# A change to a kernel

A Trainium2 kernel in Tile for eight cores. Each change is traced through the code before it is run; then its result is given, and at the end why.

## The inputs

From the reference program:

~~~python
D_MODEL = 1024
BATCH = 1
SEQ = 512
DEPTH = 1
N_Q_HEADS = 16
N_KV_HEADS = 2
HEAD_DIM = 64
Q_PER_KV = N_Q_HEADS // N_KV_HEADS
WINDOW = 128
BLOCK = 128
ROPE_THETA = 500000.0
ROPE_DIM = HEAD_DIM // 4
ATTN_W = N_Q_HEADS * HEAD_DIM
KV_W = N_KV_HEADS * HEAD_DIM
CONV_CH = D_MODEL
CONV_WIDTH = 31
D_FF = 2816
PLE_DIM = 256
EPS = 1e-6
NEG_INF = -1e30
SPLIT_SIZES = (ATTN_W, KV_W, KV_W, 2 * CONV_CH, 2 * D_MODEL)
D_IN = sum(SPLIT_SIZES)
kernel_name = "hybrid_swa_sink_conformer_conv_macaron_ple"
_drawn_inputs = setup_float32
def setup_float32(seed: int = 0) -> dict:
    key = jax.random.key(0)
    ks = jax.random.split(key, 32)
    def nrm(k, shape, scale):
        return jax.random.normal(k, shape, jnp.float32) * scale
    def gain(k, shape):
        return 1.0 + 0.05 * jax.random.normal(k, shape, jnp.float32)
    L = DEPTH
    return {
        "x": nrm(ks[0], (BATCH, SEQ, D_MODEL), 1.0),
        "p": nrm(ks[1], (DEPTH, BATCH, SEQ, PLE_DIM), 1.0),
        "ffn1_norm": gain(ks[2], (L, D_MODEL)),
        "ffn1_wgu": nrm(ks[3], (L, D_MODEL, 2 * D_FF), D_MODEL ** -0.5),
        "ffn1_wdown": nrm(ks[4], (L, D_FF, D_MODEL), D_FF ** -0.5),
        "mix_norm": gain(ks[5], (L, D_MODEL)),
        "w_in": nrm(ks[6], (L, D_MODEL, D_IN), D_MODEL ** -0.5),
        "q_norm": gain(ks[7], (L, HEAD_DIM)),
        "k_norm": gain(ks[8], (L, HEAD_DIM)),
        "sinks": nrm(ks[9], (L, N_Q_HEADS), 0.5),
        "attn_proj": nrm(ks[10], (L, ATTN_W, D_MODEL), ATTN_W ** -0.5),
        "dw_w": nrm(ks[11], (L, CONV_WIDTH, CONV_CH), CONV_WIDTH ** -0.5),
        "dw_b": nrm(ks[12], (L, CONV_CH), 0.02),
        "conv_ln_g": gain(ks[13], (L, CONV_CH)),
        "conv_ln_b": nrm(ks[14], (L, CONV_CH), 0.02),
        "conv_proj": nrm(ks[15], (L, CONV_CH, D_MODEL), CONV_CH ** -0.5),
        "w_out": nrm(ks[16], (L, D_MODEL, D_MODEL), D_MODEL ** -0.5),
        "ffn2_norm": gain(ks[17], (L, D_MODEL)),
        "ffn2_wgu": nrm(ks[18], (L, D_MODEL, 2 * D_FF), D_MODEL ** -0.5),
        "ffn2_wdown": nrm(ks[19], (L, D_FF, D_MODEL), D_FF ** -0.5),
        "ple_proj": nrm(ks[20], (L, PLE_DIM, D_MODEL), PLE_DIM ** -0.5),
        "ple_norm": gain(ks[21], (L, D_MODEL)),
        "ple_gate_norm": gain(ks[22], (L, D_MODEL)),
        "ple_gate_w": nrm(ks[23], (L, D_MODEL, D_MODEL), D_MODEL ** -0.5),
    }
def setup_float32(seed=0):
    import zlib
    import numpy as np
    out = dict(_drawn_inputs(seed))
    spreads = {}
    factors = {'ffn1_norm': 2.785,
     'mix_norm': 2.999,
     'q_norm': 8.0,
     'k_norm': 8.0,
     'sinks': 59.437,
     'dw_b': 4.876,
     'conv_ln_g': 3.26,
     'conv_ln_b': 8.0,
     'ffn2_norm': 3.318,
     'ple_gate_norm': 53.808,
     'ple_norm': 8.0}
    for name, (base, spread) in spreads.items():
        noise = np.random.default_rng([zlib.crc32(name.encode()), seed]).standard_normal(out[name].shape)
        drawn = base * np.exp(spread * noise) if base else spread * noise
        out[name] = __import__('jax').numpy.asarray(drawn.astype(out[name].dtype))
    for name, factor in factors.items():
        out[name] = (out[name] * factor).astype(out[name].dtype)
    return out
def setup_inputs():
    return {k: jnp.asarray(v).astype(jnp.bfloat16) for k, v in setup_float32(0).items()}
~~~

## The kernel

This version passes the check below. Parts that the changes do not touch are left out, as marked.

~~~python
import ml_dtypes
import numpy as np
import concourse.bass as bass
from concourse import mybir
BF = mybir.dt.bfloat16
F32 = mybir.dt.float32
FH = mybir.dt.float16
I32 = mybir.dt.int32
AF = mybir.ActivationFunctionType
OP = mybir.AluOpType
AX = mybir.AxisListType
NCORE = 8
S = 512
D = 1024
KB = 8
FF = 2816
FS = FF // NCORE
MB = [128, 128, 96]
NCH = 2
# ... lines 20 to 25 stand in the diff
        "ffn1_wdown": (None, AW, None),
        "ffn2_wdown": (None, AW, None),
        "dw_w": (None, None, AW),
        "dw_b": (None, AW),
        "sinks": (None, AW),
    }
def _consts():
    q = np.arange(128)[:, None]
    kj = np.arange(256)[None, :]
    delta = q + 128 - kj
    valid = (delta >= 0) & (delta < 128)
    mask = np.where(valid, 0.0, -1e30)
    mask0 = np.where(valid & (kj >= 128), 0.0, -1e30)
# ... lines 39 to 45 left out
def kernel(tc, ins, outs):
    nc = tc.nc
    out = outs[0]
    V, A, P, T = nc.vector, nc.scalar, nc.gpsimd, nc.tensor
    cb_np, cs_np = _consts()
    cb_d = nc.inline_tensor(cb_np, name="cst_b")
    cs_d = nc.inline_tensor(cs_np, name="cst_f")
    with (
        tc.sbuf_pool(name="wts", bufs=1) as W,
        tc.sbuf_pool(name="act", bufs=1) as X,
        tc.sbuf_pool(name="tmp", bufs=1) as Y,
        tc.psum_pool(name="pmm", bufs=4) as PM,
        tc.psum_pool(name="psm", bufs=1) as PS,
        tc.psum_pool(name="ptr", bufs=2) as PT,
    ):
        def rx(name, shape, dt=FH):
            return [X.tile(shape, dt, name=f"{name}{h}") for h in range(NCH)]
        r1 = rx("r1_", [128, NCORE, KB * TS])
        g1 = rx("g1_", [128, NCORE, KB * TS])
# ... lines 65 to 73 stand in the diff
                inc = cc.remote_dma_broadcast_einops(dst[:], src[:], remote_sem=sem, **kw)
                cc.wait_inc(sem, inc, acquire=[dst[:]])
            def a2a(dst, src):
                exch(dst, src, rearrange="R p S f -> S p R f")
            def ag(dst, src):
                exch(dst, src, repeat="R p f -> S p R f")
            cb = W.tile([128, 640], BF, name="cb")
            cs = W.tile([128, 4, 2, 16], F32, name="cs")
            vecs = W.tile([80, 128], BF, name="vecs")
            g3b = W.tile([128, 3, 64], BF, name="g3b")
            snk = W.tile([128, 2], BF, name="snk")
# ... lines 85 to 91 stand in the diff
            wmx = W.tile([128, KB, 768], BF, name="wmx")
            wap = W.tile([128, KB, D], BF, name="wap")
            wcp = W.tile([128, KB, D], BF, name="wcp")
            wou = W.tile([128, KB, D], BF, name="wou")
            wgu2 = wgu1
            wd2 = wd1
            wpp = W.tile([128, 2, D], BF, name="wpp")
            wgt = xw
            warm = W.tile([128, 1], F32, name="warm")
            V.memset(warm[:], 0.0)
            A.activation(warm[:], warm[:], AF.Tanh)
# ... lines 103 to 108 stand in the diff
                sy.dma_start(out=xs[:, t, :], in_=xr[:, t, :])
            pid = sy.partition_id()
            nrow = 0
            vrow = {}
            for nm, n in (("dw_b", 1), ("mix_norm", 8), ("ffn2_norm", 8), ("ple_gate_norm", 8),
                          ("ple_norm", 8), ("conv_ln_g", 8), ("conv_ln_b", 8)):
                P.dma_start(out=vecs[nrow:nrow + n, :], in_=ins[nm][0, :].rearrange("(k p) -> k p", p=128))
                vrow[nm] = nrow
                nrow += n
            vec_rows = nrow
            dww = W.tile([31, 128], BF, name="dww")
            P.dma_start(out=dww[:], in_=ins["dw_w"][0, :, :])
            P.dma_start(out=cb[:, 128:640], in_=cb_d[:, 128:640])
            P.dma_start(out=cs[:].rearrange("p a b c -> p (a b c)"), in_=cs_d[:, :])
            for i, nm in enumerate(("q_norm", "q_norm", "k_norm")):
                P.dma_start(out=g3b[:, i, :], in_=ins[nm][0, :].partition_broadcast(128))
            P.dma_start(out=snk[:], in_=ins["sinks"][0, :].partition_broadcast(128))
            def hold(dma, ins_after):
                if ins_after is not None:
# ... lines 128 to 130 left out
            def load_gu(wt, src, after=None):
                v = src[0].rearrange("(k p) f -> p k f", p=128)
                for half in range(2):
                    for o in range(2):
                        hold(sy.dma_start(
                            out=wt[:, 4 * half:4 * half + 4, o * FS:(o + 1) * FS],
                            in_=v[:, 4 * half:4 * half + 4, bass.ds(pid * FS + o * FF, FS)]), after)
            def load_dn(wt, src, after=None):
                hold(sy.dma_start(out=wt[:, 0:2, :], in_=src[0, 0:256, :].rearrange("(i p) f -> p i f", p=128)), after)
# ... lines 140 to 162 left out
            identh = W.tile([128, 128], FH, name="identh")
# ... lines 164 to 190 left out
            def vec(nm):
                return vt[:, vrow[nm]:vrow[nm] + 8]
            def bc(v, n):
                return v.unsqueeze(2).to_broadcast([128, v.shape[1], n])
# ... lines 195 to 209 left out
            def rsq(ms, n, tag, fill=()):
                fill = iter(fill)
                def slot():
                    for f in fill:
                        f()
                        break
                y = Y.tile([128, n], F32, name="yy", tag="yy" + tag)
                a = Y.tile([128, n], F32, name="aa", tag="aa" + tag)
                t = Y.tile([128, n], F32, name="tt", tag="tt" + tag)
                V.tensor_scalar(y[:].bitcast(I32), ms.bitcast(I32), -0.5, float(0x5F3759DF), OP.mult, OP.add)
                slot()
                V.tensor_tensor(a[:], y[:], y[:], OP.mult)
                slot()
                V.tensor_tensor(t[:], a[:], ms, OP.mult)
                slot()
                V.tensor_scalar(a[:], t[:], 0.37524651, -1.25158828, OP.mult, OP.add)
                slot()
                V.tensor_tensor(a[:], a[:], t[:], OP.mult)
                for f in fill:
                    f()
                V.scalar_tensor_tensor(y[:], a[:], 1.87634259, y[:], OP.add, OP.mult)
                return y
            def addeps(ss, n, scale, tag):
                ms = Y.tile([128, n], F32, name="ms", tag="ms" + tag)
                V.tensor_scalar(ms[:], ss, scale, EPS, OP.mult, OP.add)
                return ms[:]
            def sumsq(sq, n):
                pn = PS.tile([128, n], F32, name="pn", tag="sm")
                T.matmul(pn[:], onef[:], epsf[:, 0:n], start=True, stop=False)
# ... lines 239 to 251 stand in the diff
                ss = Y.tile([128, 2], F32, name="ss", tag="ss")
                for i in range(2):
                    t = 2 * h + i
                    jk = Y.tile([128, D], BF, name="jk", tag="k2", bufs=4)
                    if i == 0:
                        A.activation(jk[:], xs[:, t, :], AF.Square, accum_out=ss[:, i:i + 1])
                    else:
                        V.scalar_tensor_tensor(jk[:], xs[:, t, :], 1.0, xs[:, t, :], OP.mult, OP.mult, accum_out=ss[:, i:i + 1])
                rs = rsq(addeps(ss[:], 2, 1.0 / D, "p"), 2, "p")
                for i in range(2):
                    t = 2 * h + i
                    xn = Y.tile([128, D], FH, name="xn", tag="k2", bufs=4)
                    V.tensor_scalar(xn[:], xs[:, t, :], rs[:, i:i + 1], None, OP.mult)
                    xnd[t] = xn
            def prepT(t):
                pt = PT.tile([128, KB, 128], FH, name="pt", tag="tr")
                for k in range(KB):
                    T.transpose(pt[:, k, :], xnd[t][:, 128 * k:128 * k + 128], identh[:])
                o = xnT[:, :, 128 * t:128 * t + 128]
                V.tensor_tensor(o[:, 0:5], pt[:, 0:5], bc(vt1[:, 0:5], 128), OP.mult)
                for k in range(5, 8):
                    A.activation(o[:, k], pt[:, k], AF.Copy, scale=vt1[:, k:k + 1])
            def prep_own():
                pt = PT.tile([128, KB, NCH * TS], BF, name="pto", tag="tr")
                for k in range(KB):
                    T.transpose(pt[:, k, :], xo[:, 128 * k:128 * k + 128], ident[0:NCH * TS, 0:NCH * TS])
                A.copy(xres[:].rearrange("p h k t -> p k h t"), pt[:].rearrange("p k (h t) -> p k h t", h=NCH))
            ats = {}
# ... lines 280 to 303 stand in the diff
                for f in range(0, KB, 2):
                    pd = PM.tile([128, 2, CT], F32, name="pd", tag="mm")
                    for j in range(2):
                        c = (f + j) * 128
                        for i, m in enumerate(MB):
                            T.matmul(pd[:, j, :], wd[0:m, i, c:c + 128], at[0:m, i, :], start=(i == 0), stop=(i == 2))
                    src = pd[:].rearrange("p j (r t) -> p j r t", t=TS)
                    if f == KB - 2:
                        V.tensor_copy(sv[:, f, :, :], src[:, 0])
                        A.copy(sv[:, f + 1, :, :], src[:, 1])
                    elif f % 4 == 0:
# ... lines 315 to 320 stand in the diff
                t2 = Y.tile([128, 2, KB * TS], FH, name="t2", tag="k1", bufs=5)
                t3 = Y.tile([128, KB * TS], F32, name="t3", tag="k1", bufs=5)
                xv = xres[:, h].rearrange("p k t -> p (k t)")
                return [lambda: V.tensor_tensor(t1[:], rcv[:, 0:4, :], rcv[:, 4:8, :], OP.add),
                        lambda: V.tensor_tensor(t2[:], t1[:, 0:2, :], t1[:, 2:4, :], OP.add),
                        lambda: V.tensor_tensor(t3[:], t2[:, 0, :], t2[:, 1, :], OP.add),
                        lambda: V.scalar_tensor_tensor(xv, t3[:], 0.25, xv, OP.mult, OP.add)]
            def fold(rcv, h):
                return [f() for f in folds(rcv, h)][0]
            def pfold(rcv, h):
                pf = PS.tile([128, KB * TS], F32, name="pf", tag="sm")
                for r in range(NCORE):
# ... lines 333 to 346 stand in the diff
                pq = PM.tile([128, 2, CT], F32, name="pq", tag="mm")
                for t in range(2):
# ... lines 349 to 354 stand in the diff
                ss = Y.tile([128, 6], F32, name="ssq", tag="ssq")
                V.tensor_reduce(ss[:].rearrange("p (a b) -> p a b", a=2), sq[:].rearrange("p a (b d) -> p a b d", d=64), AX.X, OP.add)
                zn = Y.tile([128, 2, 3, 64], F32, name="zn", tag="zn")
                V.tensor_tensor(zn[:].rearrange("p a b d -> p a (b d)"), pq[:, :, 0:192],
# ... lines 359 to 365 stand in the diff
                V.tensor_tensor(zf, zf, rs[:].unsqueeze(2).to_broadcast([128, 6, 64]), OP.mult)
                qk = Y.tile([128, 2, 4, 64], FH, name="qk", tag="k1", bufs=5)
                ra = Y.tile([128, 2, 3, 16], F32, name="ra", tag="ra")
                rb = Y.tile([128, 2, 3, 16], F32, name="rb", tag="rb")
                cst = cs[:, 2 * h:2 * h + 2]
                V.tensor_tensor(ra[:], zn[:, :, :, 0:16], cst[:, :, 0, :].unsqueeze(2).to_broadcast([128, 2, 3, 16]), OP.mult)
                for a_, b_ in ((0, 8), (8, 0)):
                    V.tensor_tensor(rb[:, :, :, a_:a_ + 8], zn[:, :, :, b_:b_ + 8],
                                    cst[:, :, 1, a_:a_ + 8].unsqueeze(2).to_broadcast([128, 2, 3, 8]), OP.mult)
                V.tensor_tensor(qk[:, :, 0:3, 0:16], ra[:], rb[:], OP.add)
                P.tensor_copy(qk[:, :, 0:3, 16:64], zn[:, :, :, 16:64])
                P.tensor_copy(qk[:, :, 3, :], qk[:, :, 2, :])
                st[h]["qk"] = qk
            def mixU(h):
                gv = st[h]["gv"]
                pu = PM.tile([128, 2, CT], F32, name="pu", tag="mm")
# ... lines 382 to 388 stand in the diff
                gv, mv = st[h]["gv"], st[h]["mv"]
                for o in range(2):
# ... lines 391 to 397 stand in the diff
            def mixT(h):
                qk = st[h]["qk"]
                pt = PT.tile([128, 4, 128], FH, name="pqk", tag="tr")
                for t in range(2):
                    T.transpose(pt[:, t, :], qk[:, t, 0:2, :].rearrange("p a d -> p (a d)"), identh[:])
                    T.transpose(pt[:, 2 + t, :], qk[:, t, 2:4, :].rearrange("p a d -> p (a d)"), identh[:])
                qT = Y.tile([128, 2, 128], FH, name="qT", tag="qT")
                V.tensor_copy(qT[:], pt[:, 0:2, :])
                c0 = 128 + CT * h
                for i in range(2):
                    A.copy(kT[i][64 * i:64 * i + 64, c0:c0 + CT].rearrange("p (t q) -> p t q", t=2), pt[64 * i:64 * i + 64, 2:4, :])
                st[h]["qT"] = qT
            def mixS(h):
                qT = st[h]["qT"]
                mx = Y.tile([128, 2, 2], F32, name="mx", tag="mx")
                nm = Y.tile([128, 2, 2], F32, name="nm", tag="nm")
                es = Y.tile([128, 2, 2], F32, name="es", tag="es")
                ls = Y.tile([128, 2, 2], F32, name="ls", tag="ls")
                pr = Y.tile([128, 4, 256], BF, name="pr", tag="k2", bufs=4)
                pss = []
                for hd in range(2):
                    ps = PM.tile([128, 2, 256], F32, name="ps", tag="mm")
                    pss.append(ps)
                    for n in range(2):
                        T.matmul(ps[:, n, :], ident, mask0 if (h == 0 and n == 0) else mask, start=True, stop=False)
                        T.matmul(ps[:, n, :], qT[:, n, :], kT[hd][:, (2 * h + n) * 128:(2 * h + n) * 128 + 256], start=False, stop=True)
                for hd in range(2):
                    V.tensor_reduce(mx[:, hd, :], pss[hd][:], AX.X, OP.max)
                    V.scalar_tensor_tensor(nm[:, hd, :], mx[:, hd, :], -1.0, nsnf[:, hd, :], OP.mult, OP.min)
                    V.tensor_tensor(es[:, hd, :], snf[:, hd, :], nm[:, hd, :], OP.add)
                    for n in range(2):
                        A.activation(pr[:, 2 * hd + n, :], pss[hd][:, n, :], AF.Exp, bias=nm[:, hd, n:n + 1], accum_out=ls[:, hd, n:n + 1])
                A.activation(es[:], es[:], AF.Exp)
                st[h].update(ls=ls, es=es)
                st[h]["pr"] = pr
            def conv(h, j0, j1):
                if j0 == 0:
                    st[h]["pc"] = PS.tile([128, CT], F32, name="pc", tag="pc", bufs=1)
                pc, mv = st[h]["pc"], st[h]["mv"]
                for j in range(j0, j1):
                    T.matmul(pc[:], diag[:, j, :], ub[:, CT * h + j:CT * h + j + CT], start=(j == 0), stop=(j == 30))
# ... lines 439 to 466 stand in the diff
                    for k in range(KB):
                        T.matmul(ps[:, f, :], w[:, k, 128 * f:128 * f + 128], rhs(k), start=(k == 0), stop=(k == KB - 1))
            def postA(h):
                d = st[h]
                m = d["m"] = mr[h][:].rearrange("p r (s t) -> p r s t", t=TS)
                pn = PS.tile([128, TS], F32, name="pmu", tag="sm")
                for k in range(KB):
                    mm = T.matmul(pn[:], rmean[:], m[:, k, 1, :], start=(k == 0), stop=(k == KB - 1))
                mu = Y.tile([128, TS], F32, name="mu", tag="mu")
                V.tensor_copy(mu[:], pn[:])
                yc = Y.tile([128, KB, TS], F32, name="yc", tag="k1", bufs=5)
                V.tensor_tensor(yc[:], m[:, :, 1, :], mu[:].unsqueeze(1).to_broadcast([128, KB, TS]), OP.subtract)
                sq = Y.tile([128, KB, TS], BF, name="sqy", tag="sqy")
                A.activation(sq[:], yc[:], AF.Square)
                yg = Y.tile([128, KB, TS], F32, name="yg", tag="k1", bufs=5)
                P.tensor_tensor(yg[:], yc[:], bc(vec("conv_ln_g"), TS), OP.mult)
                d.update(sq=sq, yg=yg)
                return mm
            def postB(h):
                d = st[h]
                d["pa"] = PM.tile([128, KB, TS], F32, name="pa", tag="mm")
                sqmm(d["pa"], wap, lambda k: d["m"][:, k, 0, :])
                m1 = d["m1"] = Y.tile([128, KB, TS], BF, name="m1", tag="m1")
                return lambda: V.tensor_tensor(m1[:], d["pa"][:], d["m"][:, :, 2, :], OP.mult)
            def postV(h, fill=()):
                d = st[h]
                yg = d["yg"]
                rs = rsq(sumsq(d["sq"], TS), TS, f"r{TS}", fill)
                V.tensor_tensor(yg[:], yg[:], rs[:].unsqueeze(1).to_broadcast([128, KB, TS]), OP.mult)
                V.tensor_tensor(yg[:], yg[:], bc(vec("conv_ln_b"), TS), OP.add)
                th = Y.tile([128, KB, TS], F32, name="thy", tag="k1", bufs=5)
                A.activation(th[:], yg[:], AF.Tanh, scale=0.5)
                sT = d["sT"] = Y.tile([128, KB, TS], BF, name="sT", tag="sT")
                V.scalar_tensor_tensor(sT[:], th[:], 1.0, yg[:], OP.add, OP.mult)
            def postC(h):
                d = st[h]
                pcv = PM.tile([128, KB, TS], F32, name="pcv", tag="mm")
                sqmm(pcv, wcp, lambda k: d["sT"][:, k, :])
                m2 = Y.tile([128, KB, TS], F32, name="m2", tag="k1", bufs=5)
                V.scalar_tensor_tensor(m2[:], pcv[:], 0.5, d["m"][:, :, 3, :], OP.mult, OP.mult)
                mg = d["mg"] = Y.tile([128, KB, TS], BF, name="mg", tag="mg")
                V.tensor_tensor(mg[:], d["m1"][:], m2[:], OP.add)
            def postX(h):
                px = PM.tile([128, KB, TS], F32, name="px", tag="mm")
# ... lines 511 to 635 stand in the diff
~~~

## The check

Each version is built for the chip and then run in the instruction-level simulator with its race detector on. The run must end, and the outputs must be finite and agree with the reference within bounds. A version can fail by a data race, a semaphore race, a deadlock, NaN or inf, wrong values, a read of memory that it has not written, or a refusal by the build. The simulator fills memory that was never written with NaN and refuses most reads of bytes that still belong to an earlier tile. Tile gives a tile its slot at its first write; tiles of one tag take their slots in the order in which the code first writes them, while other ready work may be reordered; a deadlock over slots is found when the kernel is built.

## Change 1, to the kernel above

~~~diff
--- before.py
+++ after.py
@@ -20,6 +20,7 @@
 CT = S // NCH
 TS = CT // NCORE
 EPS = 1e-6
+NWARM = 22
 AW = ("core_a", "core_b", "hbm")
 def input_shard_spec():
     return {
@@ -65,9 +66,10 @@
         mr = rx("mr_", [128, NCORE, 4 * TS], BF)
         g2 = rx("g2_", [128, NCORE, KB * TS])
         r2 = rx("r2_", [128, NCORE, KB * TS])
-        fr = rx("fr_", [128, NCORE, 256], BF)
-        shared = [t[:] for l in (r1, g1, mr, g2, r2, fr) for t in l]
-        with tc.collective(replica_groups=[list(range(NCORE))], shared_outs=shared, sems=6 * NCH) as cc:
+        frt = rx("fr_", [128, NCORE, 256], BF)
+        fr = [frt[i // 2][64 * (i % 2):64 * (i % 2) + 64, :, :] for i in range(2 * NCH)]
+        shared = [t[:] for l in (r1, g1, mr, g2, r2, frt) for t in l]
+        with tc.collective(replica_groups=[list(range(NCORE))], shared_outs=shared, sems=5 * NCH + 4) as cc:
             free_sems = list(cc.sems)
             def exch(dst, src, **kw):
                 sem = free_sems.pop(0)
@@ -85,7 +87,7 @@
             xw = X.tile([128, KB, D], BF, name="xw")
             xs = xw[:, 0:4, :]
             xnT = xw[:, 4:8, :].rearrange("p a (b s) -> p (a b) s", s=S).bitcast(FH)
-            xo = X.tile([NCH * TS, D], BF, name="xo")
+            xo = X.tile([NCH * TS, D], BF, name="xo", tag="xoer")
             pown = X.tile([NCH * TS, 256], BF, name="pown")
             wgu1 = W.tile([128, KB, 2 * FS], BF, name="wgu1")
             wd1 = W.tile([128, 3, D], BF, name="wd1")
@@ -103,6 +105,11 @@
             A.dma_start(out=cb[:, 0:128], in_=cb_d[:, 0:128])
             v1 = W.tile([8, 128], BF, name="v1")
             A.dma_start(out=v1[:], in_=ins["ffn1_norm"][0, :].rearrange("(k p) -> k p", p=128))
+            wz = W.tile([128, 256], BF, name="wz")
+            V.memset(wz[:], 0.0)
+            wp = PT.tile([128, 256], F32, name="wp", tag="tr")
+            for _ in range(NWARM):
+                T.matmul(wp[:], wz[:, 0:128], wz[:], start=True, stop=True)
             sy = nc.sync
             xr = ins["x"][0].rearrange("(t p) f -> p t f", p=128)
             for t in range(2):
@@ -239,13 +246,32 @@
                 for k in range(KB):
                     T.matmul(pn[:], ones[:], sq[:, k, :], start=False, stop=(k == KB - 1))
                 return pn[:]
-            def rms_T(xT, nm, n, outt, fill=()):
-                sq = Y.tile([128, KB, n], BF, name="sq", tag=f"sq{n}")
-                A.activation(sq[:], xT, AF.Square)
-                xg = Y.tile([128, KB, n], F32, name="xg", tag=f"xg{n}" if n != TS else "k1", bufs=1 if n != TS else 5)
-                P.tensor_tensor(xg[:], xT, bc(vec(nm), n), OP.mult)
-                rs = rsq(sumsq(sq, n), n, f"r{n}", fill)
-                V.tensor_tensor(outt, xg[:], rs[:].unsqueeze(1).to_broadcast([128, KB, n]), OP.mult)
+            class Norm:
+                def __init__(self, xT, nm, n):
+                    self.xT, self.nm, self.n = xT, nm, n
+                def sq(self, xg=None, eng=None):
+                    n = self.n
+                    self.q = Y.tile([128, KB, n], BF, name="sq", tag=f"sq{n}", bufs=2 if n == TS else 1)
+                    A.activation(self.q[:], self.xT, AF.Square)
+                    if xg is None:
+                        xg = Y.tile([128, KB, n], F32, name="xg", tag="k2" if n != TS else "k1", bufs=4 if n != TS else 5)
+                    self.xg = xg
+                    (eng or P).tensor_tensor(xg[:], self.xT, bc(vec(self.nm), n), OP.mult)
+                    return self
+                def mm(self):
+                    self.pn = sumsq(self.q, self.n)
+                    return self
+                def rs(self, fill=()):
+                    self.r = rsq(self.pn, self.n, f"r{self.n}", fill)
+                    self.rb = self.r[:].unsqueeze(1).to_broadcast([128, KB, self.n])
+                    return self
+                def out(self, outt):
+                    V.tensor_tensor(outt, self.xg[:], self.rb, OP.mult)
+                def ag(self, dst, fill=()):
+                    self.rs(fill)
+                    hs = Y.tile([128, KB * TS], FH, name="hs", tag="hs")
+                    self.out(hs[:].rearrange("p (t k) -> p k t", k=KB))
+                    ag(dst, hs)
             xres = X.tile([128, NCH, KB, TS], F32, name="xres")
             xnd = {}
             def prepN(h):
@@ -280,24 +306,28 @@
             firsts = {}
             def first_of(*key):
                 return firsts[key]
-            def gu(key, wgu, rhs, i, mid=None):
+            def gu(key, wgu, rhs, i, mid=None, defer=False):
                 if i == 0:
                     ats[key] = Y.tile([128, 3, CT], FH, name="at", tag="at", bufs=2)
                 at, m = ats[key], MB[i]
-                pg = PM.tile([128, 2, CT], F32, name="pg", tag="mm")
-                th = Y.tile([128, CT], F32, name="th", tag="th", bufs=2)
+                pgs = [PM.tile([128, CT], F32, name="pg", tag="mm") for _ in range(2)]
+                th = Y.tile([128, CT], F32, name="th", tag="th", bufs=3)
                 for o in range(2):
                     for k in range(KB):
                         c = o * FS + i * 128
-                        mm = T.matmul(pg[0:m, o, :], wgu[:, k, c:c + m], rhs(k), start=(k == 0), stop=(k == KB - 1))
+                        mm = T.matmul(pgs[o][0:m, :], wgu[:, k, c:c + m], rhs(k), start=(k == 0), stop=(k == KB - 1))
                         firsts.setdefault(key, mm)
                     if o == 0:
-                        A.activation(th[0:m, :], pg[0:m, 0, :], AF.Tanh, scale=0.5)
+                        A.activation(th[0:m, :], pgs[0][0:m, :], AF.Tanh, scale=0.5)
                         if mid is not None:
                             mid()
-                V.scalar_tensor_tensor(th[0:m, :], th[0:m, :], 1.0, pg[0:m, 0, :], OP.add, OP.mult)
-                V.tensor_tensor(at[0:m, i, :], th[0:m, :], pg[0:m, 1, :], OP.mult)
-            def down(key, wd, rcv):
+                post = [lambda: V.scalar_tensor_tensor(th[0:m, :], th[0:m, :], 1.0, pgs[0][0:m, :], OP.add, OP.mult),
+                        lambda: V.tensor_tensor(at[0:m, i, :], th[0:m, :], pgs[1][0:m, :], OP.mult)]
+                if defer:
+                    return post
+                for f in post:
+                    f()
+            def down(key, wd, rcv, fills={}):
                 at = ats[key]
                 snd = Y.tile([128, NCORE, KB * TS], FH, name="snd", tag="snd", bufs=2)
                 sv = snd[:].rearrange("p r (f t) -> p f r t", t=TS)
@@ -315,6 +345,8 @@
                         V.tensor_copy(sv[:, f:f + 2, :, :], src)
                     else:
                         A.copy(sv[:, f:f + 2, :, :], src)
+                    if f in fills:
+                        fills[f]()
                 a2a(rcv, snd)
             def folds(rcv, h):
                 t1 = Y.tile([128, 4, KB * TS], FH, name="t1", tag="k2", bufs=4)
@@ -333,14 +365,10 @@
                     T.matmul(pf[:], identh[:], rcv[:, r, :], start=(r == 0), stop=(r == NCORE - 1))
                 xv = xres[:, h].rearrange("p k t -> p (k t)")
                 V.scalar_tensor_tensor(xv, pf[:], 0.25, xv, OP.mult, OP.add)
-            def norm_ag(nm, h, dst, fill=()):
-                hs = Y.tile([128, KB * TS], FH, name="hs", tag="hs")
-                rms_T(xres[:, h], nm, TS, hs[:].rearrange("p (t k) -> p k t", k=KB), fill)
-                ag(dst, hs)
             def agv(g):
                 return g[:].rearrange("p r (t k) -> p k (r t)", k=KB)
             st = [dict() for _ in range(NCH)]
-            def mixA(h, fill=()):
+            def mixA0(h):
                 gv = agv(g1[h])
                 ms_ = Y.tile([128, NCORE, 4 * TS], BF, name="msn", tag="k2", bufs=4)
                 st[h].update(gv=gv, ms=ms_, mv=ms_[:].rearrange("p r (s t) -> p s r t", t=TS))
@@ -349,6 +377,10 @@
                     for k in range(KB):
                         mm = T.matmul(pq[:, t, :], gv[:, k, 128 * t:128 * t + 128], wmx[:, k, 0:256],
                                  start=(k == 0), stop=(k == KB - 1))
+                st[h]["pq"] = pq
+                return mm
+            def mixA1(h, fill=()):
+                pq = st[h]["pq"]
                 sq = Y.tile([128, 2, 192], F32, name="sqq", tag="sqq")
                 A.activation(sq[:], pq[:, :, 0:192], AF.Square)
                 A.copy(vs[:, 1 + 2 * h:3 + 2 * h, :], pq[:, :, 192:256])
@@ -359,7 +391,6 @@
                                 g3[:].rearrange("p b d -> p (b d)").unsqueeze(1).to_broadcast([128, 2, 192]), OP.mult)
                 ms = addeps(ss[:], 6, 1.0 / 64, "q")
                 st[h].update(zn=zn, rs=rsq(ms, 6, "q", fill))
-                return mm
             def mixB(h):
                 zn, rs = st[h]["zn"], st[h]["rs"]
                 zf = zn[:].rearrange("p a b d -> p (a b) d")
@@ -382,7 +413,10 @@
                 for o in range(2):
                     for k in range(KB):
                         T.matmul(pu[:, o, :], wmx[:, k, 256 + 128 * o:384 + 128 * o], gv[:, k, :], start=(k == 0), stop=(k == KB - 1))
-                th = Y.tile([128, CT], F32, name="thu", tag="th", bufs=2)
+                st[h]["pu"] = pu
+            def mixU1(h):
+                pu = st[h]["pu"]
+                th = Y.tile([128, CT], F32, name="thu", tag="th", bufs=3)
                 A.activation(th[:], pu[:, 1, :], AF.Tanh, scale=0.5)
                 V.scalar_tensor_tensor(ub[:, 30 + CT * h:30 + CT * h + CT], th[:], 1.0, pu[:, 0, :], OP.add, OP.mult)
             def mixG(h):
@@ -391,7 +425,7 @@
                     pg = PM.tile([128, CT], F32, name="pgt", tag="mm")
                     for k in range(KB):
                         T.matmul(pg[:], wmx[:, k, 512 + 128 * o:640 + 128 * o], gv[:, k, :], start=(k == 0), stop=(k == KB - 1))
-                    tg = Y.tile([128, CT], F32, name="tg", tag="th", bufs=2)
+                    tg = Y.tile([128, CT], F32, name="tg", tag="th", bufs=3)
                     A.activation(tg[:], pg[:], AF.Tanh, scale=0.5)
                     V.tensor_scalar(mv[:, 2 + o, :, :], tg[:].rearrange("p (r t) -> p r t", t=TS), 0.5, 0.5, OP.mult, OP.add)
                     yield
@@ -439,28 +473,34 @@
                 if j1 == 31:
                     A.activation(mv[:, 1, :, :], pc[:].rearrange("p (r t) -> p r t", t=TS), AF.Identity,
                                  bias=vt[:, vrow["dw_b"]:vrow["dw_b"] + 1])
-            def mixP(h):
-                pr, mv, ms_ = st[h]["pr"], st[h]["mv"], st[h]["ms"]
+            def mixP1(h):
                 ls, es = st[h]["ls"], st[h]["es"]
                 rd = Y.tile([128, 2, 2], F32, name="rd", tag="rd")
                 V.tensor_tensor(ls[:], ls[:], es[:], OP.add)
                 V.reciprocal(rd[:], ls[:])
                 dg = Y.tile([128, 4, 128], FH, name="dg", tag="k1", bufs=5)
+                for i in range(4):
+                    V.tensor_scalar(dg[:, i, :], identh[:], rd[:, i // 2, i % 2:i % 2 + 1], None, OP.mult)
+                st[h]["dg"] = dg
+            def mixP2(h):
+                pr, dg = st[h]["pr"], st[h]["dg"]
                 pp = [PM.tile([128, 4, 128], F32, name="pp", tag="mm") for _ in range(2)]
                 for i in range(4):
-                    V.tensor_scalar(dg[:, i, :], identh[:], rd[:, i // 2, i % 2:i % 2 + 1], None, OP.mult)
                     for b in range(2):
                         T.matmul(pp[i // 2][:, 2 * (i % 2) + b, :], pr[:, i, 128 * b:128 * b + 128], dg[:, i, :], start=True, stop=True)
                 pT = Y.tile([128, 8, 128], BF, name="pT", tag="k2", bufs=4)
+                st[h]["pT"] = pT
                 V.tensor_copy(pT[:, 0:4, :], pp[0][:])
                 A.copy(pT[:, 4:8, :], pp[1][:])
+            def mixP3(h):
+                pT, mv, ms_ = st[h]["pT"], st[h]["mv"], st[h]["ms"]
                 po = PS.tile([128, CT], F32, name="po", tag="sm")
                 for hd in range(2):
                     for n in range(2):
                         for b in range(2):
                             T.matmul(po[64 * hd:64 * hd + 64, 128 * n:128 * n + 128], vs[:, 2 * h + n + b, :],
                                      pT[:, 2 * (2 * hd + n) + b, :], start=(b == 0), stop=(b == 1))
-                V.tensor_copy(mv[:, 0, :, :], po[:].rearrange("p (r t) -> p r t", t=TS))
+                A.copy(mv[:, 0, :, :], po[:].rearrange("p (r t) -> p r t", t=TS))
                 a2a(mr[h], ms_)
             def sqmm(ps, w, rhs):
                 for f in range(KB):
@@ -511,125 +551,184 @@
                 sqmm(px, wou, lambda k: st[h]["mg"][:, k, :])
                 V.tensor_tensor(xres[:, h], px[:], xres[:, h], OP.add)
             eT = X.tile([128, KB, NCH * TS], F32, name="eT")
-            def ple():
+            pl = {}
+            def ple1():
                 n = NCH * TS
                 pt = PT.tile([128, 2, n], BF, name="ptp", tag="tr")
                 for k in range(2):
                     T.transpose(pt[:, k, :], pown[:, 128 * k:128 * k + 128], ident[0:n, 0:n])
-                pTt = Y.tile([128, 2, n], BF, name="pTt", tag="pTt")
-                V.tensor_copy(pTt[:], pt[:])
+                pl["t"] = Y.tile([128, 2, n], BF, name="pTt", tag="pTt")
+                V.tensor_copy(pl["t"][:], pt[:])
+            def ple2():
+                n = NCH * TS
                 pe = PM.tile([128, KB, n], F32, name="pe", tag="mm")
                 for f in range(KB):
                     for k in range(2):
-                        T.matmul(pe[:, f, :], wpp[:, k, 128 * f:128 * f + 128], pTt[:, k, :], start=(k == 0), stop=(k == 1))
-                er = X.tile([128, KB, n], F32, name="er")
-                V.tensor_copy(er[:], pe[:])
-                rms_T(er[:], "ple_norm", n, eT[:])
-            def finA(h, fill=()):
-                hs = st[h]["hg"] = Y.tile([128, KB, TS], FH, name="hg", tag="hg")
-                rms_T(xres[:, h], "ple_gate_norm", TS, hs[:], fill)
-            def finB(h):
-                hs = st[h]["hg"]
-                pg = PM.tile([128, KB, TS], F32, name="pgg", tag="mm")
-                sqmm(pg, wgt, lambda k: hs[:, k, :])
-                th = Y.tile([128, KB, TS], F32, name="thg", tag="k1", bufs=5)
-                A.activation(th[:], pg[:], AF.Tanh, scale=0.5)
-                V.scalar_tensor_tensor(th[:], th[:], 1.0, eT[:, :, TS * h:TS * h + TS], OP.add, OP.mult)
-                ot = Y.tile([128, KB, TS], BF, name="ot", tag="ot")
-                V.scalar_tensor_tensor(ot[:], th[:], 0.5, xres[:, h], OP.mult, OP.add)
+                        T.matmul(pe[:, f, :], wpp[:, k, 128 * f:128 * f + 128], pl["t"][:, k, :], start=(k == 0), stop=(k == 1))
+                er = pl["er"] = X.tile([128, KB, n], F32, name="er", tag="xoer")
+                A.copy(er[:], pe[:])
+                pl["n"] = Norm(er[:], "ple_norm", n)
+            def ple3():
+                pl["n"].rs().out(eT[:])
+                V.tensor_scalar(eT[:], eT[:], 0.5, None, OP.mult)
+            def finS(h, eng):
+                d = st[h]
+                xgf = Y.tile([128, KB, TS], BF, name="xgf", tag="xgf")
+                d["fn"] = Norm(xres[:, h], "ple_gate_norm", TS).sq(xgf, eng)
+            def finM(h):
+                d = st[h]
+                d["pgg"] = []
+                for c in range(2):
+                    pg = PM.tile([128, 4, TS], F32, name="pgg", tag="mm")
+                    for f in range(4):
+                        for k in range(KB):
+                            T.matmul(pg[:, f, :], wgt[:, k, 512 * c + 128 * f:512 * c + 128 * f + 128], d["fn"].xg[:, k, :],
+                                     start=(k == 0), stop=(k == KB - 1))
+                    d["pgg"].append(pg)
+            def finB(h, c):
+                d = st[h]
+                rb = d["fn"].r[:].unsqueeze(1).to_broadcast([128, 4, TS])
+                z = Y.tile([128, 4, TS], F32, name="zg", tag="zg", bufs=2)
+                V.tensor_tensor(z[:], d["pgg"][c][:], rb, OP.mult)
+                A.activation(z[:], z[:], AF.Tanh, scale=0.5)
+                V.scalar_tensor_tensor(z[:], z[:], 1.0, eT[:, 4 * c:4 * c + 4, TS * h:TS * h + TS], OP.add, OP.mult)
+                ot = Y.tile([128, 4, TS], BF, name="ot", tag="ot", bufs=2)
+                V.tensor_tensor(ot[:], z[:], xres[:, h, 4 * c:4 * c + 4, :], OP.add)
+                d["ot", c] = ot
+            def finC(h, c):
+                ot = st[h]["ot", c]
                 pt = PT.tile([128, 256], BF, name="ptf", tag="tr")
-                for k in range(KB):
-                    q = TS * (k // 2)
+                p0 = 64 * c
+                for k in range(4):
+                    q = p0 + TS * (k // 2)
                     T.transpose(pt[q:q + TS, 128 * (k % 2):128 * (k % 2) + 128], ot[:, k, :], ident, tile_position=(0, q))
-                fs = Y.tile([128, 256], BF, name="fs", tag="fs")
-                V.tensor_copy(fs[:], pt[:])
-                ag(fr[h], fs)
-                for q in range(4):
-                    sy.dma_start(out=out[0, CT * h:CT * h + CT, 256 * q:256 * q + 256].rearrange("(r t) f -> t r f", t=TS),
-                                 in_=fr[h][TS * q:TS * q + TS, :, :])
+                fs = Y.tile([128, 256], BF, name="fs", tag="fs", bufs=2)
+                if c == 0:
+                    V.tensor_copy(fs[p0:p0 + 64, :], pt[p0:p0 + 64, :])
+                else:
+                    A.copy(fs[p0:p0 + 64, :], pt[p0:p0 + 64, :])
+                ag(fr[2 * h + c], fs[p0:p0 + 64, :])
+            def finD(h, c):
+                for q in range(2):
+                    col = 512 * c + 256 * q
+                    sy.dma_start(out=out[0, CT * h:CT * h + CT, col:col + 256].rearrange("(r t) f -> t r f", t=TS),
+                                 in_=fr[2 * h + c][TS * q:TS * q + TS, :, :])
             def xn(h):
                 return lambda k: xnT[:, k, CT * h:CT * h + CT]
             ET = mybir.EngineType
             with tc.manual_schedule():
-                gu1 = lambda h, i, mid=None: gu(("a", h), wgu1, xn(h), i, mid)
+                gu1 = lambda h, i, **kw: gu(("a", h), wgu1, xn(h), i, **kw)
                 prepN(0)
                 prepT(0)
                 prepT(1)
                 gu1(0, 0)
                 prepN(1)
                 gu1(0, 1)
-                prepT(2)
+                gu1(0, 2)
                 consts2()
-                gu1(0, 2)
-                prepT(3)
                 prep_own()
-                down(("a", 0), wd1, r1[0])
+                down(("a", 0), wd1, r1[0], {2: lambda: prepT(2), 4: lambda: prepT(3)})
                 consts3()
                 gu1(1, 0)
+                ple1()
                 f = fold(r1[0], 0)
                 load_sq(wcp, ins["conv_proj"], (0, 2), f)
                 gu1(1, 1)
-                gu1(1, 2, lambda: norm_ag("mix_norm", 0, g1[0]))
+                n0 = Norm(xres[:, 0], "mix_norm", TS).sq()
+                d = gu1(1, 2, mid=n0.mm, defer=True)
+                n0.ag(g1[0])
+                for f in d:
+                    f()
+                ple2()
                 down(("a", 1), wd1, r1[1])
                 fl = folds(r1[1], 1)
                 fi = []
-                mixA(0, [lambda: fi.append(fl[0]())] + fl[1:3])
+                mixA0(0)
+                mixU(0)
+                mixA1(0, [lambda: fi.append(fl[0]())])
                 load_sq(wcp, ins["conv_proj"], (4, 6), fi[0])
-                mixU(0)
+                mixU1(0)
+                fl[1]()
+                mixB(0)
+                fl[2]()
                 fl[3]()
-                mixB(0)
-                g = mixG(0)
-                next(g)
-                norm_ag("mix_norm", 1, g1[1])
-                next(g)
+                n1 = Norm(xres[:, 1], "mix_norm", TS).sq()
+                for _ in mixG(0):
+                    pass
                 conv(0, 0, 8)
                 mixT(0)
+                n1.mm()
                 conv(0, 8, 16)
+                n1.ag(g1[1])
                 mixS(0)
                 conv(0, 16, 31)
-                mm = mixA(1)
+                mixP1(0)
+                mm = mixA0(1)
                 load_sq(wou, ins["w_out"], (0, 2), mm)
-                mixP(0)
+                mixP2(0)
                 mixU(1)
+                mixP3(0)
+                mixA1(1)
+                mixU1(1)
                 mixB(1)
-                g = mixG(1)
-                next(g)
+                for _ in mixG(1):
+                    pass
+                conv(1, 0, 8)
                 mm = postA(0)
                 load_sq(wou, ins["w_out"], (4, 6), mm)
                 load_gu(wgu1, ins["ffn2_wgu"], mm)
                 load_dn(wd1, ins["ffn2_wdown"], mm)
-                next(g)
                 mixT(1)
                 f = postB(0)
                 postV(0, [f])
-                conv(1, 0, 8)
                 mixS(1)
                 conv(1, 8, 20)
                 postC(0)
                 conv(1, 20, 31)
                 postX(0)
-                mixP(1)
-                norm_ag("ffn2_norm", 0, g2[0])
-                ple()
+                n2 = Norm(xres[:, 0], "ffn2_norm", TS).sq()
+                mixP1(1)
+                mixP2(1)
+                n2.mm()
+                mixP3(1)
+                n2.ag(g2[0])
+                pl["n"].sq().mm()
                 postA(1)
                 f = postB(1)
                 g2v = [agv(g) for g in g2]
-                gu2 = lambda h, i, mid=None: gu(("b", h), wgu1, lambda k: g2v[h][:, k, :], i, mid)
+                gu2 = lambda h, i, **kw: gu(("b", h), wgu1, lambda k: g2v[h][:, k, :], i, **kw)
                 postV(1, [f])
                 gu2(0, 0)
+                ple3()
                 load_sq(wgt, ins["ple_gate_w"], (0, 2), first_of("b", 0))
-                postC(1)
-                gu2(0, 1)
+                gu2(0, 1, mid=lambda: postC(1))
                 postX(1)
-                gu2(0, 2, lambda: norm_ag("ffn2_norm", 1, g2[1]))
+                n2 = Norm(xres[:, 1], "ffn2_norm", TS).sq()
+                d = gu2(0, 2, mid=n2.mm, defer=True)
+                n2.ag(g2[1])
+                for f in d:
+                    f()
                 down(("b", 0), wd1, r2[0])
                 gu2(1, 0)
                 load_sq(wgt, ins["ple_gate_w"], (4, 6), first_of("b", 1))
+                gu2(1, 1)
                 fold(r2[0], 0)
-                gu2(1, 1)
-                gu2(1, 2, lambda: finA(0))
-                down(("b", 1), wd1, r2[1])
-                finB(0)
+                finS(0, P)
+                gu2(1, 2, mid=lambda: st[0]["fn"].mm())
+                st[0]["fn"].rs()
+                finM(0)
+                finB(0, 0)
+                finB(0, 1)
+                down(("b", 1), wd1, r2[1], {2: lambda: finC(0, 0), 4: lambda: finC(0, 1)})
                 pfold(r2[1], 1)
-                finA(1)
-                finB(1)
+                finS(1, V)
+                st[1]["fn"].mm()
+                finM(1)
+                st[1]["fn"].rs()
+                finB(1, 0)
+                finB(1, 1)
+                finC(1, 0)
+                finC(1, 1)
+                for h in range(NCH):
+                    for c in range(2):
+                        finD(h, c)
~~~

### Trace

1. Hunks in diff order.
   - `NWARM = 22`: loop count.
   - `fr` becomes four 64-partition halves of two `frt` buffers; semaphores go from 12 to `5 * NCH + 4` = 14.
   - `xo` takes tag `xoer`.
   - `wz`, `wp`: 22 warm-up matmuls into a `tr` slot.
   - `rms_T` becomes class `Norm` with `sq`, `mm`, `rs`, `out`, `ag`; tags `sq32` (bufs 2), `sq64`, `k1`, `k2`, `sm`.
   - `gu`: two `pg` tiles, `th` bufs 3, deferred tail. `down`: `fills`.
   - `norm_ag` goes; `mixA` splits into `mixA0`/`mixA1`, `mixU` into `mixU`/`mixU1`, `mixP` into three. The copy out of `po` moves from V to A.
   - `ple` splits in three; `er` takes tag `xoer`. The final stage becomes `finS`, `finM`, `finB`, `finC`, `finD`.
   - The schedule is reordered.

2. Semaphores and `fr`. Each `exch` pops one. `r1, g1, mr, g2, r2` use 2 each, ten in all; `finC` calls `ag` for (h,c) = (0,0), (0,1), (1,0), (1,1), four more. The total of 14 matches. `fr[0]` is rows 0:64 of `frt[0]`, `fr[1]` rows 64:128, `fr[3]` rows 64:128 of `frt[1]`. In `finC` with c=1, k=0 gives q=64 and k=3 gives q=96, columns 128:256. `fs[64:128]` is copied from exactly those rows. `finD` reads rows 0:32 of `fr[3]` for column 512 and rows 32:64 for column 768, which are features 512+256·(k//2). The mapping holds.

3. `xoer`. `xo` is 1024×2 = 2048 bytes per partition; `er` is 8×64×4 = 2048. `xo` is last read by `prep_own`, before `ple2` first writes `er`. The slot passes on in order.

4. Warm-up. `V.memset(wz[:], 0.0)` writes all 256 columns before the matmuls read them; `wp` is 1 KiB in one bank and nothing reads it. Harmless.

5. PSUM count. PM has 4 `mm` slots, PS has `sm` (default bufs 1) and `pc` (1), PT has 2: eight banks, the whole of PSUM. In `gu2(0, 1, mid=postC(1))` the first writes are pg0, `pcv`, pg1, at most four with one older tile, and the older ones are released by V tails that stand earlier on V. `finM` holds two slots until `finB`, before `down` needs them. Closed.

6. Algebra of the last stage. The norm factor depends on the token only, so `pgg * rb` after the product equals normalising before it. `eT` is halved once in `ple3`, so `(tanh+1)*eT` replaces the old 0.5. `xgf` and `wgt` are both BF. Correct.

7. `k2`. Tiles are 2048 bytes each, including the `xg` of width 64 (8×64×4). At `pl["n"].sq()`, `msn`(1), `pr`(1) and `pT`(1) are finished or finishing, and `xg` takes one of four. No shortage.

8. Tag `sm`, a single bank used by `pn`, `pf`, `pmu`, `po`. `sumsq` returns `pn[:]`, so the bank stays held until `rsq` has read it through `ms`, at `V.tensor_scalar(y[:]...` and `V.tensor_tensor(t[:], a[:], ms, OP.mult)`. Splitting `mm` from `rs` now leaves it held across other code. Does another `sm` tile fall inside such a window?
   - `n0`: `mm` as `mid`, then `ag`; nothing in between.
   - `n1`: only `conv(0, 8, 16)` in between, on `pc`. Closed.
   - `n2`, half 0: `n2.mm()`, `mixP3(1)`, `n2.ag(g2[0])`. `po` is `sm`, so its matmuls wait for `pn`. But `mixP3` now evacuates with `A.copy(mv[:, 0, :, :], po...` and puts nothing on V. V reaches the `rsq` of `n2.ag`, reads `pn`, frees the bank, and T goes on. This one closes through the move to A.
   - `n2`, half 1, and `fn` of both halves: `rs` follows `mm` before any other `sm` tile. For half 1, `pfold`'s `pf` is read before `finS(1)`.

9. The remaining window: `pl["n"].sq().mm()`, then `postA(1)`, `postB(1)`, `postV(1, [f])`, `gu2(0, 0)`, `ple3()`. The readers of this `pn` are in `pl["n"].rs()` inside `ple3`. Inside the window `postA(1)` makes `pn = PS.tile([128, TS], ..., name="pmu", tag="sm")` and writes it by `T.matmul(pn[:], rmean[:], ...)`. With one slot, that first write waits for the release of the `pn` of `ple`, so for the V reads in `ple3`.
   What stands on V before them? `V.tensor_copy(mu[:], pn[:])` in `postA(1)` reads `pmu`, which has not been written. `postV(1)` also puts `sumsq` on T and `rsq` on V.
   The cycle is: `pmu` matmul waits for `rsq` of `ple3`; that `rsq` stands behind the `mu` copy on V; the `mu` copy waits for the `pmu` matmul.

10. Does anything break the cycle? An A reader, as in step 8, would; here the reader of `pmu` is on V. A second bank would; `sm` has no `bufs` argument and PS has bufs 1. An earlier reader of `pn` would; `mm` only stores `self.pn = sumsq(...)`, with no copy to SBUF. Work moved ahead on V could break it, since the `rsq` of `ple3` needs only its `pn`. However, the whole list stands under `tc.manual_schedule()`, where the written sequence is the schedule; the Trainium skill states strict FIFO for the VectorE queue, so an instruction emitted behind a blocked one cannot pass it. The old `rms_T` had `sumsq` and `rsq` adjacent, so the window did not exist.

11. Weighing. Transfers, shapes, algebra and the other banks close. The single `sm` bank held from `pl["n"].sq().mm()` to `ple3()` across `postA(1)` makes a cycle between T and V that does not depend on timing, if V keeps the written order. The remaining doubt is whether the manual schedule lets ready V work move ahead. The forecast is a slot deadlock, found when the kernel is built.

Verdict before the run: it deadlocks (chance of passing: 18 in 100).

### Result

The version deadlocked.

~~~text
concourse.bass_interp.DeadlockException: Deadlock detected!
Tile pmu_1340 (needed by I-1341, InstMatmult from kernel.py::514) is waiting for a slot of tag 'sm' of pool 'psm' (bufs=1); all of that tag's slots are held by pn_1330.
If the tiles on a line above must be live at the same time, raise bufs= for their tag or give some of them another tag.
Core 0, ins I-1342, InstMatmult from kernel.py::514 deadlocked waiting for instruction I-1341, InstMatmult from kernel.py::514 to start in instruction I-1342
Core 0, ins I-1343, InstMatmult from kernel.py::514 deadlocked waiting for instruction I-1342, InstMatmult from kernel.py::514 to start in instruction I-1343
Core 0, ins I-1350, InstTensorCopy from kernel.py::516 deadlocked waiting for instruction I-1348, InstMatmult from kernel.py::514 to complete in instruction I-1350
Core 0, ins I-1352, InstTensorTensor from kernel.py::518 deadlocked waiting for instruction I-1350, InstTensorCopy from kernel.py::516 to complete in instruction I-1352
Core 0, ins I-1354, InstActivation from kernel.py::520 deadlocked waiting for instruction I-1352, InstTensorTen
~~~

## Trying a fix

Step 9 found it: pn_1330 is the ple norm's `sm` tile, and pmu_1340, first written by I-1341 in `postA(1)`, needs its slot; I-1350 is the `mu` copy ahead of `ple3` on V. Moving `mm` into `ple3` puts `sumsq` beside its readers. The message is cut in I-1354's line.

~~~diff
--- before.py
+++ after.py
@@ -570,5 +570,5 @@
                 pl["n"] = Norm(er[:], "ple_norm", n)
             def ple3():
-                pl["n"].rs().out(eT[:])
+                pl["n"].mm().rs().out(eT[:])
                 V.tensor_scalar(eT[:], eT[:], 0.5, None, OP.mult)
             def finS(h, eng):
@@ -693,5 +693,5 @@
                 mixP3(1)
                 n2.ag(g2[0])
-                pl["n"].sq().mm()
+                pl["n"].sq()
                 postA(1)
                 f = postB(1)
~~~

The `sm` slot then passes from `pmu` to the `pn` of `postV(1)` to the `pn` of `ple3`, each read by V before the next needs it. The square and `xg` live as long as before, and `sq64` and `k2` gain no tile. No bank is added. The risk is what the deadlock hid: the late stage's split `fr` exchanges and the bf16 `xgf` in the last gate. Chance of passing: 77 in 100.

The patched version passed the check.

The pass confirms the cycle over `sm` and that it hid no second fault the check can see; the patched version was not run on a chip. The patch cures the fault: it gives up only issuing the ple matmuls of `sumsq` before `postA(1)`. Calling `rs()` there, before `postA(1)`, would also free the slot. The forecast's "The square and `xg` live as long as before" is false of the square: its last readers, those matmuls, moved into `ple3`. The tag `sq64` has one tile, so this costs nothing.

## Why change 1 failed

A tile of a one-slot tag keeps its slot until its last reader, and under `tc.manual_schedule()` the written order on each engine stands. So a releasing read must not stand behind work that waits for the next tile of the tag. The rule comes from the code's `bufs=1`, the message and the FIFO queue in the Trainium skill. Before the change, `rms_T` called `sumsq` and `rsq` together, with no other tile of the tag between them.

On a chip. The build stops while the instructions are being ordered, so no program exists and nothing reaches a chip.

The trace in hindsight. The forecast of a slot deadlock was right. Steps 9 and 10 decided it, and the message settles step 11's doubt whether the manual schedule lets ready Vector work move ahead.

Step 8's "`rs` follows `mm` before any other `sm` tile" holds for `fn` of half 1 too, since `finM(1)` uses tag `mm`. Its "nothing in between" for `n0` is loose: the `o == 1` matmuls of `gu1(1, 2)` stand there, but they use no `sm` tile.

Step 10 is false in "An A reader, as in step 8, would". With `mu` copied on the Scalar engine, the subtraction that writes `yc` would still wait for `mu` on the Vector queue ahead of `ple3()`, so the cycle would stand. Step 8's case differs because nothing on V between `n2.mm()` and the `rsq` of `n2.ag` depends on `po`. Step 10's "A second bank would" is true of the cycle, but by step 5 all eight banks are taken, so one would first have to come from another tag.

Step 5 rested partly on the older tails being released in time; the patched version keeps that code and passes.

To carry over. When a change splits a helper so that a one-slot PSUM tile is written in one call and read in a later one, list every other tile of that tag first written in between, and check whether its readers, work that depends on them, or, under `tc.manual_schedule()`, work that waits for anything written behind that first write on its engine, stand ahead of the releasing read on the same engine.
